# A change to a kernel

A Trainium2 kernel in raw Bass. Each change is traced through the code before it is run; then its result is given, and at the end why.

## The inputs

From the reference program:

~~~python
D_MODEL = 1024
BATCH = 1
SEQ = 256
DEPTH = 2
GRID_W = 64
CTX_LEN = 256
HEAD_DIM = 64
A_HEADS = 8
A_KV_HEADS = 2
A_WINDOW = 128
A_BLOCK = 128
B_HEADS = 8
NA_ROWS = 8
NA_COLS = 16
QA_W = A_HEADS * HEAD_DIM
KVA_W = A_KV_HEADS * HEAD_DIM
QKVB_W = B_HEADS * HEAD_DIM
EVEN_SPLITS = (QA_W, QA_W + KVA_W, QA_W + 2 * KVA_W, QA_W + 2 * KVA_W + QKVB_W, QA_W + 2 * KVA_W + 2 * QKVB_W)
EVEN_IN = QA_W + 2 * KVA_W + 3 * QKVB_W
EVEN_OUT = (A_HEADS + B_HEADS) * HEAD_DIM
C_HEADS = 16
C_Q_RANK = 384
C_KV_RANK = 256
C_NOPE = 64
C_ROPE = 32
C_V = 64
C_IN = C_Q_RANK + C_KV_RANK + C_ROPE
C_OUT = C_HEADS * C_V
Q_BLOCK = 128
D_FF = 4 * D_MODEL
N_EVEN = (DEPTH + 1) // 2
N_ODD = DEPTH // 2
ROPE_THETA = 10000.0
NORM_EPS = 1e-6
NEG_INF = -1e30
DEPTH_2 = 1
EPS = 1e-6
DN_HEADS = 4
DN_DK = 128
DN_DV = 128
DN_KEY = DN_HEADS * DN_DK
DN_VAL = DN_HEADS * DN_DV
DN_CONV = 3
CHUNK = 64
SC_WIDTH = 512
SC_CONV = 3
FN_GROUPS = 4
FN_GROUP_DIM = 128
N_BRANCH = 3
def setup_inputs(seed=0):
    out = dict(first_inputs(seed))
    for name, value in second_inputs(seed + 1).items():
        if name != "x":
            out[name + "_2"] = value
    return out
def setup_inputs(seed=0):
    import zlib
    import numpy as np
    out = dict(_drawn_inputs(seed))
    spreads = {}
    factors = {'norm_mix': 6.616,
     'a_q_norm': 8.0,
     'a_k_norm': 8.0,
     'a_sink': 8.0,
     'b_q_norm': 8.0,
     'b_k_norm': 8.0,
     'b_rpb': 8.0,
     'o_qa_norm': 8.0,
     'o_kva_norm': 6.375,
     'o_qn_nope': 8.0,
     'o_qn_rope': 8.0,
     'o_kn_nope': 8.0,
     'o_kn_rope': 8.0,
     'ctx_2': 52.552,
     'c_ctx_2': 64.0,
     'b_mod_2': 4.518,
     'norm1_g_2': 8.0,
     'dn_a_log_2': 3.57,
     'dn_dt_bias_2': 2.796,
     'dn_onorm_g_2': 200.0,
     'b_gate_2': 22.071,
     'norm2_g_2': 64.0,
     'final_g_2': 28.005,
     'w_fn_out_2': 5.574}
    for name, (base, spread) in spreads.items():
        noise = np.random.default_rng([zlib.crc32(name.encode()), seed]).standard_normal(out[name].shape)
        drawn = base * np.exp(spread * noise) if base else spread * noise
        out[name] = jnp.asarray(drawn.astype(out[name].dtype))
    for name, factor in factors.items():
        out[name] = (out[name] * factor).astype(out[name].dtype)
    return out
~~~

## The kernel

This version passes the check below. Parts that the changes do not touch are left out, as marked.

~~~python
from contextlib import ExitStack
import numpy as np
import concourse.bass as bass
from concourse import mybir
F32 = mybir.dt.float32
F32R = mybir.dt.float32r
ALU = mybir.AluOpType
ACT = mybir.ActivationFunctionType
AX = mybir.AxisListType
P = 128
D = 1024
DC = D // P
LAT = 256
TOK = 512
SLOT = 4096
RING = 3
ARENA = 24300
GRID = 64
HD = 64
EVEN_HEADS = 16
MLA_HEADS = 16
MLA_QK = 96
# ... lines 23 to 31 left out
PARTS = 3
# ... lines 33 to 35 left out
ADA_WIDE = 32
STRIP = 32
def columns(sizes):
    at, out = 0, {}
# ... lines 40 to 50 left out
SHARED, N_SHARED = columns([("ident", P), ("ones", P), ("eps", 1), ("fold", ADA_WIDE)])
C0, N_C0 = columns([("avg", STRIP), ("spread", P), ("rot", P), ("cos", LAT), ("sin", LAT), ("window", 2 * LAT), ("near", 2 * LAT)])
C1, N_C1 = columns([("avg", STRIP), ("spread", P), ("avg96", STRIP), ("spread96", MLA_QK), ("mean_kr", STRIP), ("rot96", MLA_QK), ("cos96", LAT), ("sin96", LAT)])
C2, N_C2 = columns([("until0", P), ("until1", P), ("off0", P), ("off1", P), ("offT0", P), ("offT1", P),
# ... lines 55 to 72 left out
def const_arrays():
# ... lines 74 to 78 left out
    shared[:, SHARED["fold"]] = np.tile(np.eye(ADA_WIDE), (P // ADA_WIDE, 1))
    c0 = np.zeros((P, N_C0), np.float32)
    strip, spread = np.arange(STRIP)[None, :], (i % STRIP == j // HD).astype(np.float32)
# ... lines 82 to 119 left out
WEIGHTS = {
    "ada0": (D, 512, 12), "ada1": (D, 512, 12), "ada2": (D, 512, 12),
    "even_in": (D, 512, 4), "even_in_a": (D, 256, 1), "even_out": (D, 512, 2),
    "mlp_up0": (D, 512, 8), "mlp_down0": (D, 512, 8),
    "odd_in": (D, 512, 1), "odd_in_b": (D, 160, 1), "uq": (Q_RANK, 768, 2), "ukv": (KV_RANK, 1024, 2),
    "odd_out": (D, 512, 2), "mlp_up1": (D, 512, 8), "mlp_down1": (D, 512, 8),
    "in2": (D, 512, 8), "in2_ba": (D, STRIP, 1),
# ... lines 127 to 133 stand in the diff
            return ctx.enter_context(nc.sbuf_tensor(name, [P, *shape], F32))
        sems = {}
        def sem(name):
            if name not in sems:
                sems[name] = ctx.enter_context(nc.semaphore(name))
            return sems[name]
        slab_at = -(-nc.sbuf_base // 32) * 32
        slab = sb("slab", DC * TOK + ARENA)
# ... lines 142 to 147 left out
        consts = sb("consts", N_C2)
# ... lines 149 to 164 left out
        fold = shared[:, SHARED["fold"]]
# ... lines 166 to 175 left out
        def carve():
            at = [0]
            def take(*shape):
                n = int(np.prod(shape))
                a = arena[:, at[0]:at[0] + n]
                at[0] += n
                assert at[0] <= ARENA
                if len(shape) == 1:
                    return a
                if len(shape) == 2:
                    return a.rearrange("p (a b) -> p a b", b=shape[1])
                return a.rearrange("p (a b c) -> p a b c", b=shape[1], c=shape[2])
            return take
        take = carve()
        near = take(8, 2 * LAT)
# ... lines 191 to 197 stand in the diff
        k1h = take(MLA_HEADS, TOK)
        v1 = take(4, D)
        cq = take(3, LAT)
# ... lines 201 to 206 stand in the diff
        def split_tensor(name, *shape, at=None):
            n = int(np.prod(shape))
            if at is None:
                at = placed[0]
                placed[0] += n
            assert at + n <= DC * TOK + ARENA
            t = nc.alloc_sbuf_tensor_at(name, [P, *shape], F32R, offset=slab_at + 4 * at)
# ... lines 214 to 219 stand in the diff
        relu_at = placed[0] - DC * TOK
        relu = {"mlp0": arena[:, relu_at:relu_at + 3 * TOK].rearrange("p (a b) -> p a b", b=TOK),
                "ffn": sq.rearrange("p a b -> p (a b)").rearrange("p (a b) -> p a b", b=LAT)}
        relu["mlp1"] = relu["mlp0"]
        HID = {}
        for name, chunks, width in (("mlp0", 8, TOK), ("mlp1", 16, LAT), ("ffn", FF2 // P, LAT)):
            first = placed[0] + (0 if name == "ffn" else 3 * TOK)
            HID[name] = [split_tensor(f"{name}_hidden_{part}", chunks, width, at=first + n * chunks * width)
# ... lines 228 to 237 left out
        take = carve()
# ... lines 239 to 267 left out
        Xb, VN, KD, BV, S = ([work[:, (2 * n + d) * 512:(2 * n + d + 1) * 512] for d in range(2)] for n in range(5))
        take = carve()
# ... lines 270 to 282 left out
        def filled(eng, tag):
            b, _, n = groups[tag]
            eng.wait_ge(psum_filled[b], n + 1)
        def drained(eng, tag):
            b, n, _ = groups[tag]
            eng.wait_ge(psum_drained[b], n + 1)
        def bank(tag):
            return banks[groups[tag][0]]
        def free(tag):
            return psum_drained[groups[tag][0]]
        def columns512(a):
            return a.rearrange("p a b -> p (a b)").rearrange("p (k c) -> p k c", c=512)
        def even_units():
            units = []
# ... lines 297 to 316 left out
        def odd_units():
            units = []
            for pair in range(MLA_HEADS // 2 * 2):
                t = pair % 2
                for hd in (pair // 2 * 2, pair // 2 * 2 + 1):
                    rows = slice((hd % 2) * HD, (hd % 2) * HD + HD)
                    units.append(dict(
                        q=q1[0:MLA_QK, hd, t * P:(t + 1) * P], k=k1h[0:MLA_QK, hd, :], n=TOK, bias=None, sink=None,
                        v=[v1[:, kt, hd * HD:(hd + 1) * HD] for kt in range(4)],
                        c=hd // 2, rows=rows, cols=slice(t * P, (t + 1) * P), last=hd % 2 == 1 and t == 1))
            return units
        ATT = {
            "even": dict(units=even_units(), scale=HD ** -0.5, prob=prob, probT=probT, width=TOK, lag=4),
            "odd": dict(units=odd_units(), scale=MLA_QK ** -0.5, prob=prob1, probT=probT1, width=LAT, lag=4),
        }
        ADA_BATCHES = [[(0, 0, 4)], [(0, 4, 12)], [(1, 0, 10)], [(1, 10, 12), (2, 0, 6)], [(2, 6, 12)]]
        ADA_ORDER = [(batch, n, blk) for batch, runs in enumerate(ADA_BATCHES)
                     for n, lo, hi in runs for blk in range(lo, hi)]
        ADA_SIZES = [sum(hi - lo for _, lo, hi in runs) for runs in ADA_BATCHES]
        ADA_ENDS = [sum(ADA_SIZES[:batch + 1]) for batch in range(len(ADA_BATCHES))]
        ADA_START, ADA_ATT = 4, 18
        ada_steps = [7 * j // 4 for j in range(ADA_ATT)]
        ada_ended = {"even": {ada_steps[ADA_ENDS[batch] - ADA_START - 1]: batch for batch in (1, 2)}, "odd": {0: 3}}
        def even_items():
            return [dict(tag=("even", i), rows=slice(0, P), w=TOK, avg=k0("avg"), spread=k0("spread"),
                         squares=prob, raw=qk[:, i, :],
                         outs=[(slice(0, P), par("gain_even")[:, i:i + 1], qk[:, i, :])]) for i in range(13)]
        def q_items():
            return [dict(tag=("uq", i), rows=slice(0, MLA_QK), w=LAT, avg=k1("avg96")[0:MLA_QK, :], spread=k1("spread96"),
                         squares=prob1, raw=q1[0:MLA_QK, i, :],
                         outs=[(slice(0, MLA_QK), par("gain_q96")[0:MLA_QK, :], q1[0:MLA_QK, i, :])])
                    for i in range(MLA_HEADS)]
        def k_items():
            raws = probT1 + prob1[4:]
            return [dict(tag=("uk", i), rows=slice(0, P), w=TOK, avg=k1("avg"), spread=k1("spread"),
                         squares=prob1, raw=raws[i % RAWS],
                         outs=[(slice(hf * HD, hf * HD + HD), par("gain_kn")[hf * HD:hf * HD + HD, :],
                                k1h[0:HD, 2 * i + hf, :]) for hf in range(2)]) for i in range(8)]
        def kr_items():
            return [dict(tag=("kr", 0), rows=slice(64, 96), w=TOK, mat=k1("mean_kr")[64:96, :],
                         outs=[(slice(64, 96), par("gain_kr")[64:96, :], krope[64:96, :])])]
        RAWS = 5
        ITEMS = {"even": even_items(), "uq": q_items(), "uk": k_items(), "kr": kr_items()}
        ROPE = {
            "even": ([qk[:, c, 0:LAT] for c in range(5)], slice(0, P), k0("rot"), k0("cos"), k0("sin"), rtmp,
                     [("even", c) for c in range(5)]),
            "uq": ([q1[0:MLA_QK, i, :] for i in range(MLA_HEADS)], slice(0, MLA_QK), k1("rot96")[0:MLA_QK, :],
                   k1("cos96"), k1("sin96"), rtmp1, [("uq", i) for i in range(MLA_HEADS)]),
            "kr": ([krope[64:96, 0:LAT]], slice(64, 96), k1("rot96")[64:96, 64:96],
                   k1("cos96"), k1("sin96"), rtmp1, [("kr", 0)]),
# ... lines 367 to 373 left out
        def _(pe):
            mm = nc.tensor.matmul
            def open_group(tag, which=None):
                if which is None:
                    g = opened[0]
                    opened[0] += 1
                    b, n = g % MAIN_BANKS, g // MAIN_BANKS
                else:
                    b = SIDE_BANKS + which % 2
                    n = sum(1 for t in groups.values() if t[0] == b)
                groups[tag] = (b, n, n)
                if which is not None:
                    groups[tag] = (b, n, closed[which % 2])
                if n:
                    pe.wait_ge(psum_drained[b], n)
                return banks[b]
# ... lines 390 to 392 left out
            def close(ins, tag):
                if groups[tag][0] >= SIDE_BANKS:
                    closed[groups[tag][0] - SIDE_BANKS] += 1
                ins.then_inc(psum_filled[groups[tag][0]], 1)
            def take_block(name, blk):
# ... lines 398 to 400 left out
                rows, cols, _ = WEIGHTS[name]
# ... lines 402 to 405 left out
            def product(tag, kc, lhsT, rhs, rows=slice(0, P), width=TOK, before=None, idle=0):
                b = open_group(tag)
                keep_busy(b, idle)
                for k in range(kc):
                    if before:
                        before(k)
                    last = mm(b[rows, 0:width], lhsT(k), rhs(k), start=k == 0, stop=k == kc - 1)
                close(last, tag)
            def linear(name, act, width, before=None, tag=None, blocks=None, only=None):
                rows, cols, nb = WEIGHTS[name]
                m = 0
                for blk in blocks or range(nb):
                    w = take_block(name, blk)
                    for mi in range(cols // P):
                        t = (tag or name, m)
                        product(t, rows // P, lambda k: w[:, k, mi * P:(mi + 1) * P], act, width=width,
                                before=before if m == 0 else None)
                        m += 1
                    release_block(t)
# ... lines 425 to 436 left out
            def split_linear(name, blocks, hi, lo, width, tag, before=None, lead=False, after=None, idle=(0, 0)):
                rows, cols, _ = WEIGHTS[name]
# ... lines 439 to 447 left out
                for blk in blocks:
# ... lines 449 to 466 left out
                    for mi in range(m - first, cols // P):
# ... lines 468 to 471 left out
                        for k0 in range(0, kc, PART):
                            n = min(PART, kc - k0)
                            q = next_part((mi * kc + k0) * P, n * P, t)
                            for k in range(k0, k0 + n):
                                last = triple(b, q, k0, k, m)
# ... lines 477 to 485 left out
            def ada_block():
                batch, n, blk = ADA_ORDER[ada[0]]
# ... lines 488 to 492 left out
                if at == 0 and batch:
                    pe.wait_ge(sem("ada_copied"), batch)
                window = slice(ADA_WIDE - SIDES - row, 2 * ADA_WIDE - SIDES - row)
                for k in range(DC):
                    strip = slice(k % 4 * ADA_WIDE, (k % 4 + 1) * ADA_WIDE)
# ... lines 498 to 502 left out
            def ada_fold(batch):
                pe.wait_ge(sem("ada_copied"), batch + 1)
# ... lines 505 to 509 left out
            def norm(name, width, fill=True, idle=0):
                t = (name, "ss")
                b = open_group(t)
                keep_busy(b, idle)
                pe.wait_ge(sem(f"{name}_added"), DC - 2)
                mm(b[:, 0:width], ones, sq_sum[:, 0:width], start=True, stop=False)
                if fill:
                    ada_block()
                pe.wait_ge(sem(f"{name}_sq"), DC)
                close(mm(b[:, 0:width], ones, sq[:, (DC - 1) % 2, 0:width], start=False, stop=True), t)
            def mean_of(name, i):
                it = ITEMS[name][i]
                pe.wait_ge(sem(f"{name}_sq"), i + 1)
                t = (name, "mean", i)
                b = open_group(t, which=i)
                close(mm(b[it["rows"], 0:it["w"]], it["mat"], sq[it["rows"], i % 2, 0:it["w"]],
                         start=True, stop=True), t)
# ... lines 527 to 535 left out
            def spread_of(name, g, first=0, count=4, aside=False):
                pe.wait_ge(sem(f"{name}_inverse"), g + 1)
                for i in range(4 * g + first, min(4 * g + first + count, len(ITEMS[name]))):
                    it, strip = ITEMS[name][i], slice(i % 4 * STRIP, (i % 4 + 1) * STRIP)
                    t = (name, "spread", i)
                    b = open_group(t, which=i if aside else None)
                    close(mm(b[it["rows"], 0:it["w"]], it["spread"][strip, :], root[strip, g % 2, 0:it["w"]],
                             start=True, stop=True), t)
            def rope(name, i):
                acts, rows, swap, _, _, _, src = ROPE[name]
                pe.wait_ge(sem(f"{name}_scaled"), src[i][1] + 1)
                t = (name, "rot", i)
                b = open_group(t)
                close(mm(b[rows, 0:LAT], swap, acts[i], start=True, stop=True), t)
            def attention(name, v_tags, idle=0):
                a = ATT[name]
                units, n = a["units"], len(a["units"]) // 2
# ... lines 553 to 558 stand in the diff
                        for u, t in zip(pair, tags):
                            b = open_group(t)
                            close(mm(b[:, 0:u["n"]], u["q"], u["k"], start=True, stop=True), t)
                    if lag <= p < n + lag:
                        for j in (2 * (p - lag), 2 * (p - lag) + 1):
                            u = units[j]
                            t = (name, "t", j)
                            pe.wait_ge(sem(f"{name}_p"), j + 1)
                            b = open_group(t)
# ... lines 568 to 597 left out
            def mlp(n, width, idle):
                hi, lo = HID[f"mlp{n}"]
                keep = HIDDEN_CHUNKS[f"mlp{n}"]
                def up(q):
                    split_linear(f"mlp_up{n}", [2 * q, 2 * q + 1], lambda k: h_hi[:, k, 0:width],
                                 lambda k: h_lo[:, k, 0:width], width, lambda m: (f"mlp_up{n}", 8 * q + m),
                                 (lambda k, m: pe.wait_ge(sem(f"mlp{n}_h"), k + 1) if m == 0 else None) if q == 0
                                 else None, lead=q == 0, idle=idle)
# ... lines 606 to 629 left out
            def h_high(k):
# ... lines 631 to 633 left out
            split_linear("even_in", range(3), h_high, h_low, TOK, lambda m: ("even", m),
                         lambda k, m: pe.wait_ge(sem("mix0_h"), k + 1) if m == 0 else None, lead=True, after=even_steps,
# ... lines 636 to 651 left out
            for p in range(4):
# ... lines 653 to 666 left out
                if p == 0:
                    drained(pe, ("va", 0))
                    b = open_group(("va", 1), which=0)
# ... lines 670 to 672 left out
                    close(ins, ("va", 1))
                if p < 2:
                    spread_of("even", 2, 2 * p, 2, aside=True)
                if p == 2:
                    spread_of("even", 3, aside=True)
# ... lines 678 to 685 stand in the diff
            ada_block()
            pe.wait_ge(sem("c1_in"), 16)
            w = take_block("odd_in", 0)
            for i in range(3):
                product(("cq", i), DC, lambda k: w[:, k, i * P:(i + 1) * P], lambda k: h[:, k, 0:LAT], width=LAT,
                        before=h_ready("mix1") if i == 0 else None, idle=8 if i == 0 else 0)
            product(("ckv", 0), DC, lambda k: w[:, k, 384:512], lambda k: h[:, k, :])
            release_block(("ckv", 0))
            w = take_block("odd_in_b", 0)
            product(("ckv", 1), DC, lambda k: w[:, k, 0:P], lambda k: h[:, k, :])
            in_b = stream[-1]
            ada_block()
            for name, n, width in (("cq", 3, LAT), ("ckv", 2, TOK)):
                t = (name, "ss")
                b = open_group(t, which=n)
                for i in range(n):
                    pe.wait_ge(sem(f"{name}_sq"), i + 1)
                    ins = mm(b[:, 0:width], ones, sq[:, i % 2, 0:width], start=i == 0, stop=i == n - 1)
# ... lines 704 to 712 stand in the diff
                entry = stream[-1]
                for hi in range(8):
                    i = blk * 8 + hi
                    if i == 3:
                        ada_block()
                    product(("uq", i), 3, lambda k: w[:, k, hi * MLA_QK:(hi + 1) * MLA_QK], lambda k: cq[:, k, :],
# ... lines 719 to 724 stand in the diff
                        spread_of("uq", i // 4 - 1, 0, 2)
                    if i >= 8 and i % 4 == 0:
                        spread_of("uq", i // 4 - 2, 2, 2)
                    if i >= 9:
                        rope("uq", i - 9)
            rope("kr", 0)
# ... lines 731 to 747 left out
            release_block(("uk", 7))
# ... lines 749 to 751 left out
            for t in range(4):
                for half in range(2):
                    product(("uv", 2 * t + half), 2, lambda k: ckv[:, k, t * P:(t + 1) * P],
                            lambda k: w[:, k, half * 512:(half + 1) * 512])
                if t == 0:
# ... lines 757 to 767 stand in the diff
                   lambda k: drained(pe, ("odd", "o", k)))
            norm("mlp1", LAT, idle=4)
            mlp(1, LAT, (8, 4))
            norm("mix2", TOK, idle=6)
            pe.wait_ge(sem("c2_in"), 16)
            def gates_tokens_first():
                b = open_group(("ba", "tokens"))
                drained(pe, ("ba", "strips"))
# ... lines 776 to 791 left out
            for k in range(DC):
                pe.wait_ge(sem("mix2_h"), k + 1)
                strip = slice(k % 4 * STRIP, (k % 4 + 1) * STRIP)
# ... lines 795 to 803 left out
            def branch(blk, tag, i):
                if i == 0:
                    block_of[tag] = take_block("in2", blk)
                w = block_of[tag]
                if tag == "fu":
                    product((tag, i), DC, lambda k: h[:, k, i * P:(i + 1) * P], lambda k: w[:, k, :])
                else:
                    product((tag, i), DC, lambda k: w[:, k, i * P:(i + 1) * P], lambda k: h[:, k, 0:LAT], width=LAT)
                if i == (1 if tag == "fu" else 3):
                    release_block((tag, i))
# ... lines 814 to 867 left out
            for n in range(8):
                t, d = divmod(n, 2)
# ... lines 870 to 882 stand in the diff
            for t in range(4):
                turned(("a", t), Amat[:, t, :], 0, ("A_ready", t + 1))
# ... lines 885 to 931 left out
            split_linear("gate", range(6), lambda k: gate_hi[:, k, :], lambda k: gate_lo[:, k, :], LAT,
                         lambda m: ("gate", m), lambda k, m: pe.wait_ge(sem("gate_in"), k + 1) if m == 0 else None,
                         lead=True, after=gate_steps, idle=(14, 2))
# ... lines 935 to 937 left out
            linear("o2", lambda k: merged[:, k, :], LAT, lambda k: pe.wait_ge(sem("merged_ready"), k + 1))
            norm("ffn", LAT, False)
            split_linear("ffn_in", range(11), lambda k: h_hi[:, k, 0:LAT], lambda k: h_lo[:, k, 0:LAT], LAT,
                         lambda m: ("ffn_in", m), lambda k, m: pe.wait_ge(sem("ffn_h"), k + 1) if m == 0 else None,
                         lead=True, idle=(8, 2))
            split_linear("ffn_out", range(8), lambda k: HID["ffn"][0][:, k, :], lambda k: HID["ffn"][1][:, k, :], LAT,
                         lambda m: ("ffn_out", m), lambda k, m: pe.wait_ge(sem("ffn_hid"), k + 1) if m == 0 else None)
# ... lines 945 to 952 left out
        def raw_part(q):
            n, at, size, _ = parts[q]
# ... lines 955 to 957 left out
        PART_END = {p[3]: q for q, p in enumerate(parts) if isinstance(p[3], tuple)}
        def parts_before(name):
            return max(q for q, p in enumerate(parts) if stream[p[0]][0] == name) + 1
# ... lines 961 to 973 left out
        def _(sp):
# ... lines 975 to 977 left out
            for n, (name, blk, tag) in enumerate(stream):
                if n >= RING:
                    last = stream[n - RING][2]
                    if isinstance(last, int):
                        sp.wait_ge(sem("w_lo_ready"), last)
                    elif last[0] == "ada_used":
                        sp.wait_ge(sem("ada_used"), last[1])
                    else:
                        filled(sp, last)
                rows, cols, _ = WEIGHTS[name]
# ... lines 988 to 995 left out
        def _(act):
# ... lines 997 to 1006 left out
            def norm(name, width, chunk_ready, shift, presplit=0, late=0):
                A(warm[:, :], eps, ACT.Sqrt)
                for c in range(DC):
                    if c == 5 and presplit:
                        split_until(split[0] + presplit)
                    chunk_ready(act, c)
                    if c >= 3:
                        act.wait_ge(sem(f"{name}_added"), c - 2)
                    dst = sq[:, c % 2, 0:width] if c else sq_sum[:, 0:width]
                    A(dst, x[:, c, 0:width], ACT.Square).then_inc(sem(f"{name}_sq"), 1)
                split_until(split[0] + late)
                t = (name, "ss")
                filled(act, t)
                A(root[:, 0, 0:width], bank(t)[:, 0:width], ACT.Sqrt, bias=eps, scale=1.0 / D).then_inc(free(t), 1)
                if shift is not None:
                    norm_shift(name, width, *shift)
# ... lines 1023 to 1029 left out
            def ada_copy(batch):
                act.wait_ge(sem("ada_used"), ADA_ENDS[batch])
                if batch:
                    filled(act, ("adaT", batch - 1))
                A(ada_row, banks[ADA_BANK][:, :], ACT.Copy).then_inc(sem("ada_copied"), 1)
            def group_root(name, g):
                t = (name, "mean", g)
                items = ITEMS[name][4 * g:4 * g + 4]
                rows, w = slice(0, len(items) * STRIP), items[0]["w"]
# ... lines 1039 to 1042 left out
            def item_raw(name, i):
                it = ITEMS[name][i]
                if i % 4 == 0 and i:
                    group_root(name, i // 4 - 1)
                filled(act, it["tag"])
                A(it["squares"][i % 4][it["rows"], 0:it["w"]], bank(it["tag"])[it["rows"], 0:it["w"]], ACT.Square)\
                    .then_inc(sem(f"{name}_sq"), 1)
                if name == "uk" and i >= RAWS:
                    act.wait_ge(sem("uk_scaled"), i - RAWS + 1)
                A(it["raw"], bank(it["tag"])[it["rows"], 0:it["w"]], ACT.Copy).then_inc(free(it["tag"]), 1)
            def item_square(name, i):
                it = ITEMS[name][i]
                filled(act, it["tag"])
                if i >= 2:
# ... lines 1057 to 1067 left out
            def copy_out(tag, dst, width=TOK):
                filled(act, tag)
                A(dst, bank(tag)[:, 0:width], ACT.Copy).then_inc(free(tag), 1)
            split = [0]
            def split_until(end):
                while split[0] < end:
                    q = split[0]
                    split[0] += 1
                    n = parts[q][0]
                    if q < PARTS:
                        act.wait_ge(sem(f"first_in{q}"), 16)
                    else:
                        act.wait_ge(weights_in[n % RING], 16 * (n // RING + 1))
                    part_free(act, q)
                    A(split_part(w_hi, q), raw_part(q), ACT.Copy).then_inc(sem("w_hi_ready"), 1)
# ... lines 1083 to 1089 left out
            def mlp(name, width, func, end):
# ... lines 1091 to 1093 left out
                def high(f):
# ... lines 1095 to 1097 left out
                    A(HID[name][0][:, f % keep, :], relu[name][:, f % 3, 0:width], ACT.Copy).then_inc(sem(f"{name}_hidhi"), 1)
                for step, i in mlp_groups(name):
# ... lines 1100 to 1110 left out
                    if i % 8 == 7 or i == total - 1:
                        if name == "ffn":
                            split_until(min(end, PART_END[up_tags(name, i)[1]] + PARTS))
                        high(i)
                split_until(end)
            def attention(name):
                a = ATT[name]
# ... lines 1118 to 1124 stand in the diff
                        u = units[i]
                        t = (name, "s", i)
# ... lines 1127 to 1134 left out
                    if lag <= i < n + lag:
                        j = i - lag
                        t = (name, "t", j)
                        filled(act, t)
                        if j >= nprobT:
# ... lines 1140 to 1145 stand in the diff
            split_until(PARTS)
            split_norm("mix0", TOK, 0, 0)
            for i in range(13):
                if i == 6:
                    load(consts[:, N_C0:N_C0 + N_C1], dram["c1"], "c1_in")
                split_until(PART_END[("even", i)] + PARTS)
                item_raw("even", i)
            split_until(PART_END[("va", 0)] + PARTS)
            group_root("even", 3)
            copy_out(("va", 0), prob[4])
            split_until(PART_END[("vb", 3)])
            filled(act, ("va", 1))
            A(v0[:, :, 512:640], bank(("va", 1))[:, :].rearrange("p (t c) -> p t c", c=P), ACT.Copy)\
                .then_inc(free(("va", 1)), 1)
            split_until(PART_END[("vb", 3)] + 1)
            for t in (0, 2):
                copy_out(("vb", t), v0[:, t, 0:512])
# ... lines 1163 to 1169 stand in the diff
            filled(act, ("cq", 2))
            act.dma_start(x[:, :, LAT:TOK], dram["ctx2"]).then_inc(sem("ctx2_in"), 16)
# ... lines 1172 to 1178 left out
                    A(sq[:, i % 2, 0:width], bank((name, i))[:, 0:width], ACT.Square).then_inc(sem(f"{name}_sq"), 1)
            for at, (name, width, rank) in enumerate((("cq", LAT, Q_RANK), ("ckv", TOK, KV_RANK))):
# ... lines 1181 to 1186 stand in the diff
            filled(act, ("kr", "mean", 0))
            drained(act, ("kr", 0))
# ... lines 1189 to 1203 left out
            act.dma_start(consts[:, 0:N_C2], dram["c2"]).then_inc(sem("c2_in"), 16)
            norm("mlp1", LAT, lambda e, c: drained(e, ("odd_out", c)), None, PARTS)
            split_norm("mlp1", LAT, 1, 24)
            mlp("mlp1", LAT, ACT.Relu, parts_before("mlp_down1"))
            def mix2_ready(e, c):
                drained(e, ("mlp_down1", 24 + c))
# ... lines 1210 to 1241 left out
            for t in range(4):
                filled(act, ("vt", t))
                A(vtok[t], bank(("vt", t))[:, :].rearrange("p (a b) -> p a b", b=LAT), ACT.Copy).then_inc(free(("vt", t)), 1)
# ... lines 1245 to 1303 left out
            for c in range(DC):
                A(gate_hi[:, c, :], h[:, c, 0:LAT], ACT.Copy).then_inc(sem("gate_in_hi"), 1)
            for i in range(24):
                split_until(PART_END[("gate", i)] + PARTS)
                filled(act, ("gate", i))
                A(gates[:, i, :], bank(("gate", i))[:, 0:LAT], ACT.Sigmoid, bias=par("b_gate")[:, i:i + 1])\
                    .then_inc(free(("gate", i)), 1)
# ... lines 1311 to 1323 left out
                if i in (5, 8, 18):
# ... lines 1325 to 1332 left out
                    A(tail_hi[n], (scx, fnT, onT)[n], ACT.Copy).then_inc(sem("tail_hi"), 1)
# ... lines 1334 to 1336 left out
            norm("ffn", LAT, lambda e, c: drained(e, ("o2", c)), None, PARTS)
            split_norm("ffn", LAT, 2, 24)
            mlp("ffn", LAT, ACT.Silu, parts_before("ffn_out"))
            norm("final", LAT, lambda e, c: drained(e, ("ffn_out", c)), None)
# ... lines 1341 to 1345 left out
        def _(dve):
# ... lines 1347 to 1380 left out
            def residual(name, n, at, width, presplit=0):
                for c in range(DC):
# ... lines 1383 to 1388 stand in the diff
                        ins = V.scalar_tensor_tensor(out=x[:, c, cols], in0=bank(t)[:, cols],
                                                     scalar=mod[n][:, at + c, s:s + 1], in1=x[:, c, cols],
                                                     op0=ALU.mult, op1=ALU.add)
                    ins.then_inc(free(t), 1)
            def group_inverse(name, g):
                items = ITEMS[name][4 * g:4 * g + 4]
                rows = slice(0, len(items) * STRIP)
# ... lines 1396 to 1398 left out
            def group_scale(name, g, first=0, count=4):
                for i in range(4 * g + first, min(4 * g + first + count, len(ITEMS[name]))):
                    it = ITEMS[name][i]
                    t = (name, "spread", i)
                    filled(dve, t)
                    drained(dve, it["tag"])
                    for rows, gain, dst in it["outs"]:
                        V.scalar_tensor_tensor(out=dst, in0=it["raw"][rows, :], scalar=gain,
                                               in1=bank(t)[rows, 0:it["w"]], op0=ALU.mult, op1=ALU.mult)\
                            .then_inc(sem(f"{name}_part"), 1)
                    dve.wait_ge(sem(f"{name}_part"), (i + 1) * len(it["outs"]))
                    V.engine_nop().then_inc(sem(f"{name}_scaled"), 1)
                    V.engine_nop().then_inc(free(t), 1)
# ... lines 1412 to 1423 left out
            def rope(name, i):
                acts, rows, _, cos, sin, tmp, src = ROPE[name]
# ... lines 1426 to 1431 left out
            def attention(name):
                a = ATT[name]
# ... lines 1434 to 1442 stand in the diff
                        link(V.scalar_tensor_tensor(out=near[:, hd, :], in0=near[:, hd, :], scalar=HD ** 0.5,
                                                    in1=k0("near"), op0=ALU.mult, op1=ALU.add))
                    if i < n:
                        u = units[i]
# ... lines 1447 to 1462 left out
                    if 1 <= i < n + 1:
                        j = i - 1
                        u = units[j]
# ... lines 1466 to 1469 left out
                            link(V.tensor_tensor(stat[:, 2, j:j + 1], stat[:, 2, j:j + 1], stat[:, 3, j:j + 1], ALU.add))
# ... lines 1471 to 1477 stand in the diff
                            .then_inc(free((name, "o", c)), 1)
            split = [0]
            def split_until(end):
                while split[0] < end:
                    q = split[0]
                    split[0] += 1
                    dve.wait_ge(sem("w_hi_ready"), q + 1)
                    part_free(dve, q)
                    V.tensor_tensor(split_part(w_lo, q), raw_part(q), split_part(w_hi, q).bitcast(F32), ALU.subtract)\
                        .then_inc(sem("w_lo_ready"), 1)
# ... lines 1488 to 1556 left out
            for i in range(13):
# ... lines 1558 to 1564 left out
                if i == 12:
                    rope("even", 4)
            split_until(PART_END[("va", 0)] + PARTS)
            group_inverse("even", 3)
            split_until(PART_END[("vb", 3)] + 1)
            group_scale("even", 2)
            group_scale("even", 3)
            for t in (1, 3):
# ... lines 1573 to 1579 stand in the diff
            mlp("mlp0", TOK, parts_before("mlp_down0"), 0)
            ada_gains(1, 0)
# ... lines 1582 to 1598 left out
            for i in range(16):
# ... lines 1600 to 1606 left out
                if i in (3, 7, 10):
                    group_scale("uq", i // 4 + 1, 2, 2)
                if i in (3, 7):
                    group_inverse("uq", i // 4 + 2)
                if i == 11:
                    group_inverse("uk", 0)
                if i in (13, 14):
# ... lines 1614 to 1620 stand in the diff
            norm_root("mlp1", LAT)
            split_norm("mlp1", LAT, 1, 24)
            mlp("mlp1", LAT, parts_before("mlp_down1"), 1)
# ... lines 1624 to 1626 left out
            split_until(split[0] + PARTS)
# ... lines 1628 to 1698 left out
            def short_conv(i):
                filled(dve, ("sx", i))
                drained(dve, ("scc", i))
                V.tensor_tensor(sc_tmp[:, 0, :], bank(("sx", i))[:, 0:LAT], scx[:, i, :], ALU.mult)\
                    .then_inc(free(("sx", i)), 1)
                drained(dve, ("sx", i))
                conv3(sc_tmp[:, 1, :], sc_tmp[:, 0, :], sc_taps[:, i, :], LAT, scaled)
                link(V.tensor_copy(scx[:, i, :], sc_tmp[:, 1, :]))
            def short_gate(i):
                drained(dve, ("sb", i))
# ... lines 1709 to 1861 left out
                                ins = V.tensor_copy(S[d][:, hs(hd)], bank(("S", d, s))[:, hs(hd)])
# ... lines 1863 to 1897 left out
            for at, name in ((8, "sc_out"), (16, "fn_out"), (0, "dn_out")):
                for c in range(DC):
# ... lines 1900 to 1902 left out
                    drained(dve, ("gate", at + c))
# ... lines 1904 to 1921 left out
        def _(pool):
            def rope(name, i):
                acts, rows, _, cos, _, tmp, src = ROPE[name]
# ... lines 1925 to 1977 left out
            for c in range(DC):
                drained(pool, ("sc_out", c))
                drained(pool, ("fn_out", c))
# ... lines 1981 to 1984 left out
def kernel(**inputs):
# ... lines 1986 to 1995 left out
        return np.repeat(column(v), 2, axis=1)
    def pack(w, cols):
        k, n = w.shape
        return w.reshape(k // P, P, n // cols, cols).transpose(2, 1, 0, 3).reshape(n // cols, P, -1)
    def pack_split(w, cols):
        k, n = w.shape
        return w.reshape(k // P, P, n // cols, cols // P, P).transpose(2, 1, 3, 0, 4).reshape(n // cols, P, -1)
    def sides(u, v):
        return np.stack([column(u), column(v)], axis=2).reshape(P, -1)
    order = [hd for c in range(4) for hd in (c, c + 4)]
    e_in = a["e_w_in"][0]
    qa = e_in[:, 0:512].reshape(D, 8, HD)[:, order].reshape(D, 512)
    w = {
        "ada0": pack(a["ada_w"][0], 512), "ada1": pack(a["ada_w"][1], 512), "ada2": pack(a["w_mod_2"][0], 512),
# ... lines 2010 to 2017 stand in the diff
        "odd_out": pack(a["o_w_out"][0], 512),
        "dn_out": pack_split(a["w_dn_out_2"][0], 1024), "sc_out": pack_split(a["w_sc_out_2"][0], 1024),
        "fn_out": pack_split(a["w_fn_out_2"][0], 1024), "gate": pack_split(a["w_gate_2"][0], 512), "o2": pack(a["w_o_2"][0], 512),
        "ffn_in": pack_split(a["w_ffn_in_2"][0].reshape(D, 2, 11, 256).transpose(0, 2, 1, 3).reshape(D, 2 * FF2), 512),
        "ffn_out": pack_split(a["w_ffn_out_2"][0], 128),
    }
    for n in range(2):
        w[f"mlp_up{n}"] = pack_split(a["mlp_w1"][n], 512)
# ... lines 2026 to 2066 left out
~~~

## The check

Each version is built for the chip and then run in the instruction-level simulator with its race detector on. The run must end, and the outputs must be finite and agree with the reference within bounds. A version can fail by a data race, a semaphore race, a deadlock, NaN or inf, wrong values, a read of memory that it has not written, or a refusal by the build. The simulator fills memory that was never written with NaN and refuses most reads of bytes that still belong to an earlier tile.

## Change 1, to the kernel above

~~~diff
--- before.py
+++ after.py
@@ -127,7 +127,7 @@
     "dn_out": (512, 1024, 1), "sc_out": (512, 1024, 1), "fn_out": (512, 1024, 1),
     "gate": (D, 512, 6), "o2": (D, 512, 2), "ffn_in": (D, 512, 11), "ffn_out": (FF2, 128, 8),
 }
-SPLIT = {"even_in", "even_in_a", "mlp_up0", "mlp_down0", "mlp_up1", "mlp_down1", "ffn_in", "ffn_out", "gate", "sc_out", "fn_out", "dn_out"}
+SPLIT = {"even_out", "even_in", "even_in_a", "mlp_up0", "mlp_down0", "mlp_up1", "mlp_down1", "ffn_in", "ffn_out", "gate", "sc_out", "fn_out", "dn_out"}
 def build(nc, dram, out):
     with ExitStack() as ctx:
         def sb(name, *shape):
@@ -191,7 +191,9 @@
         qk = take(13, TOK)
         v0 = take(4, 640)
         prob = [take(TOK) for _ in range(6)]
-        probT = [take(TOK) for _ in range(4)]
+        probT = [take(TOK) for _ in range(3)]
+        assert N_C0 + N_C1 + TOK <= N_C2
+        probT.append(consts[:, N_C0 + N_C1:N_C0 + N_C1 + TOK])
         rtmp = probT[0].rearrange("p (a b) -> p a b", b=LAT)
         take = carve()
         q1 = take(MLA_HEADS, LAT)
@@ -201,6 +203,7 @@
         ckv = take(2, TOK)
         krope = take(TOK)
         prob1 = [take(TOK) for _ in range(5)]
+        kr_rows = prob1[3]
         probT1 = [take(TOK) for _ in range(4)]
         rtmp1 = take(2, LAT)
         placed = [0]
@@ -214,6 +217,7 @@
             return t[:, :, :] if len(shape) == 2 else t[:, :, :, :]
         h_hi = split_tensor("h_hi", DC, TOK)
         h_lo = split_tensor("h_lo", DC, TOK)
+        o_lo = split_tensor("o_lo", DC, TOK, at=DC * TOK + 4096 + TOK)
         parts_at = (DC * TOK + ARENA - 2 * PARTS * PART * P) // 8 * 8
         w_hi = split_tensor("w_hi", PARTS, PART, P, at=parts_at)
         w_lo = split_tensor("w_lo", PARTS, PART, P, at=parts_at + PARTS * PART * P)
@@ -553,6 +557,10 @@
                 lag = a["lag"] // 2
                 nprob, nprobT = len(a["prob"]), len(a["probT"])
                 for p in range(n + lag + 1):
+                    if name == "odd" and 3 <= p < 7:
+                        spread_of("uk", 1, p - 3, 1)
+                    if name == "odd" and p == 8:
+                        pe.wait_ge(sem("uk_scaled"), 8)
                     if p < n:
                         pair = [units[2 * p], units[2 * p + 1]]
                         tags = [(name, "s", 2 * p), (name, "s", 2 * p + 1)]
@@ -678,8 +686,8 @@
             stream[-1][2] = len(parts)
             pe.wait_ge(sem("even_roped"), 5)
             attention("even", [("va", 1)] + [("vb", t) for t in range(4)])
-            linear("even_out", lambda k: h[:, k, :], TOK,
-                   lambda k: drained(pe, ("even", "o", k)))
+            split_linear("even_out", range(2), h_high, lambda k: o_lo[:, k, :], TOK, lambda m: ("even_out", m),
+                         lambda k, m: drained(pe, ("even", "o", k)) if m == 0 else None, lead=True)
             norm("mlp0", TOK)
             mlp(0, TOK, (13, 4))
             norm("mix1", TOK)
@@ -704,9 +712,12 @@
                     if i < n - 1:
                         ins.then_inc(sem(f"{name}_used"), 1)
                 close(ins, t)
-            product(("kr", 0), DC, lambda k: w[:, k, P:P + 32], lambda k: h[:, k, :], rows=slice(64, 96))
-            in_b[2] = ("kr", 0)
-            mean_of("kr", 0)
+            b = open_group(("kr", "strips"))
+            for c in range(DC):
+                strip = slice(c % 4 * STRIP, (c % 4 + 1) * STRIP)
+                ins = mm(b[strip, :], w[:, c, P:P + 32], h[:, c, :], start=c < 4, stop=c >= 4)
+            close(ins, ("kr", "strips"))
+            in_b[2] = ("kr", "strips")
             pe.wait_ge(sem("cq_scaled"), 3)
             for blk in range(2):
                 w = take_block("uq", blk)
@@ -719,6 +730,10 @@
                             rows=slice(0, MLA_QK), width=LAT)
                     if hi == 7:
                         entry[2] = ("uq", i)
+                    if i == 0:
+                        drained(pe, ("kr", "strips"))
+                        product(("kr", 0), 1, lambda k: fold, lambda k: kr_rows, rows=slice(64, 96))
+                        mean_of("kr", 0)
                     if i and i % 4 == 0:
                         means_of("uq", i // 4 - 1)
                     if i >= 7 and i % 4 == 3:
@@ -757,11 +772,9 @@
                     means_of("uk", 1)
                 if t == 1:
                     ada_block()
-                if t >= 2:
-                    spread_of("uk", 1, 2 * (t - 2), 2)
             entry[2] = ("uv", 7)
             pe.wait_ge(sem("uq_roped"), MLA_HEADS)
-            pe.wait_ge(sem("uk_scaled"), 8)
+            pe.wait_ge(sem("uk_scaled"), 4)
             pe.wait_ge(sem("kr_copied"), MLA_HEADS)
             attention("odd", [("uv", i) for i in range(8)])
             linear("odd_out", lambda k: h[:, k, 0:LAT], LAT,
@@ -870,13 +883,13 @@
                 pe.wait_ge(sem("diag"), n + 1)
                 b = open_group(("Gb", d, t))
                 close(mm(b[:, :], ones, diagG[:, d, :], start=True, stop=True), ("Gb", d, t))
+                branch(*((6, "sx") if n < 4 else (4, "sb")), n % 4)
                 if d == 0:
                     heads(("kk", t), lambda hd: kT[:, hd, t * P:(t + 1) * P], lambda hd: kT[:, hd, t * P:(t + 1) * P],
                           which=0)
                     if t < 2:
                         heads(("qk", t), lambda hd: kT[:, hd, t * P:(t + 1) * P],
                               lambda hd: qT[:, hd, t * P:(t + 1) * P], which=1)
-                branch(*((6, "sx") if n < 4 else (4, "sb")), n % 4)
                 if n == 3:
                     ada_block()
             tokens_first("kt", kT, "k_unit")
@@ -1118,7 +1131,7 @@
                 units, n = a["units"], len(a["units"])
                 lag = a["lag"]
                 nprob, nprobT = len(a["prob"]), len(a["probT"])
-                for i in range(n + lag + 1):
+                for i in range(n + lag + 2):
                     if i % 2 == 0 and i // 2 - 1 in ada_ended[name]:
                         ada_copy(ada_ended[name][i // 2 - 1])
                     if i < n:
@@ -1140,6 +1153,12 @@
                             act.wait_ge(sem(f"{name}_pv"), j - nprobT + 1)
                         w = units[j]["n"]
                         A(a["probT"][j % nprobT][:, 0:w], bank(t)[:, 0:w], ACT.Copy).then_inc(free(t), 1)
+                    if name == "even" and n < i <= n + PARTS:
+                        split_until(split[0] + 1)
+                    if name == "even" and i >= lag + 2 and units[i - lag - 2]["last"]:
+                        c = units[i - lag - 2]["c"]
+                        act.wait_ge(sem("even_pv"), i - lag - 1)
+                        A(h_hi[:, c, :], bank(("even", "o", c))[:, :], ACT.Copy).then_inc(sem("even_ohi"), 1)
             norm("mix0", TOK, lambda e, c: e.wait_ge(sem("x_in"), 16), None)
             ada_copy(0)
             load(consts[:, 0:N_C0], dram["c0"], "c0_in")
@@ -1163,7 +1182,10 @@
             filled(act, ("vb", 3))
             load(near[:, :, :], dram["near"], "near_in")
             attention("even")
-            norm("mlp0", TOK, lambda e, c: drained(e, ("even_out", c)), None, PARTS)
+            def even_ready(e, c):
+                split_until(PART_END[("even_out", c)] + PARTS)
+                drained(e, ("even_out", c))
+            norm("mlp0", TOK, even_ready, None, late=1)
             split_norm("mlp0", TOK, 0, 24)
             mlp("mlp0", TOK, ACT.Relu, parts_before("mlp_down0"))
             norm("mix1", TOK, lambda e, c: drained(e, ("mlp_down0", 24 + c)), (1, 0))
@@ -1181,6 +1203,7 @@
                 t = (name, "ss")
                 filled(act, t)
                 A(root[:, at, 0:width], bank(t)[:, 0:width], ACT.Sqrt, bias=eps, scale=1.0 / rank).then_inc(free(t), 1)
+            copy_out(("kr", "strips"), kr_rows)
             item_square("kr", 0)
             drained(act, ("cq", 2))
             item_root("kr", 0)
@@ -1383,6 +1406,8 @@
                     if c == 5 and presplit:
                         split_until(split[0] + presplit)
                     t = (name, c)
+                    if name == "even_out":
+                        split_until(PART_END[t] + PARTS - 1)
                     filled(dve, t)
                     for s in range(width // LAT):
                         cols = slice(s * LAT, (s + 1) * LAT)
@@ -1434,9 +1459,11 @@
                 units, n = a["units"], len(a["units"])
                 sinks = [0]
                 lag = a["lag"]
-                for i in range(n + lag + 2):
+                for i in range(n + lag + 3):
                     if i % 2 == 0 and i // 2 - 3 in ada_ended[name]:
                         ada_bias(ada_ended[name][i // 2 - 3])
+                    if name == "odd" and 6 <= i < 14 and i % 2 == 0:
+                        group_scale("uk", 1, (i - 6) // 2, 1)
                     if name == "even" and 16 <= i < 32 and i % 2 == 0:
                         dve.wait_ge(sem("near_in"), 16)
                         hd = (i - 16) // 2
@@ -1471,7 +1498,15 @@
                         link(V.reciprocal(stat[:, 2, j:j + 1], stat[:, 2, j:j + 1]))
                         pr = a["prob"][j % len(a["prob"])][:, 0:u["n"]]
                         V.tensor_scalar(pr, pr, stat[:, 2, j:j + 1], None, ALU.mult).then_inc(sem(f"{name}_p"), 1)
-                    if i >= lag + 2 and units[i - lag - 2]["last"]:
+                    if name == "even":
+                        if n < i <= n + PARTS:
+                            split_until(split[0] + 1)
+                        if i >= lag + 3 and units[i - lag - 3]["last"]:
+                            c = units[i - lag - 3]["c"]
+                            dve.wait_ge(sem("even_ohi"), c + 1)
+                            V.tensor_tensor(o_lo[:, c, :], bank(("even", "o", c))[:, :], h_hi[:, c, :].bitcast(F32),
+                                            ALU.subtract).then_inc(free(("even", "o", c)), 1)
+                    elif lag + 2 <= i < n + lag + 2 and units[i - lag - 2]["last"]:
                         c = units[i - lag - 2]["c"]
                         dve.wait_ge(sem(f"{name}_pv"), i - lag - 1)
                         V.tensor_copy(h[:, c, 0:a["width"]], bank((name, "o", c))[:, 0:a["width"]])\
@@ -1573,7 +1608,8 @@
                 filled(dve, ("vb", t))
                 V.tensor_copy(v0[:, t, 0:512], bank(("vb", t))[:, :]).then_inc(free(("vb", t)), 1)
             attention("even")
-            residual("even_out", 0, 16, TOK, PARTS)
+            residual("even_out", 0, 16, TOK)
+            split_until(parts_before("even_out") + PARTS)
             ada_gains(0, 1)
             norm_root("mlp0", TOK)
             split_norm("mlp0", TOK, 0, 24)
@@ -1614,7 +1650,6 @@
                     group_scale("uk", 0, 2 * (i - 13), 2)
                 rope("uq", i)
             group_inverse("uk", 1)
-            group_scale("uk", 1)
             attention("odd")
             residual("odd_out", 1, 16, LAT, PARTS)
             ada_gains(1, 1)
@@ -2010,8 +2045,8 @@
         "even_in": np.concatenate([pack_split(np.concatenate([e_in[:, 512:640], qa, e_in[:, 768:1664]], 1), 512),
                                    pack(e_in[:, 1792:2304], 512)]),
         "even_in_a": pack_split(np.concatenate([e_in[:, 1664:1792], e_in[:, 640:768]], 1), 256),
-        "even_out": pack(np.concatenate([a["e_w_out"][0][:512].reshape(8, HD, D)[order].reshape(512, D),
-                                         a["e_w_out"][0][512:]], 0), 512),
+        "even_out": pack_split(np.concatenate([a["e_w_out"][0][:512].reshape(8, HD, D)[order].reshape(512, D),
+                                               a["e_w_out"][0][512:]], 0), 512),
         "odd_in": pack(a["o_w_in"][0][:, :512], 512), "odd_in_b": pack(a["o_w_in"][0][:, 512:], 160),
         "uq": pack(a["o_w_uq"][0], 768),
         "ukv": pack(a["o_w_ukv"][0].reshape(KV_RANK, 16, 2, HD).transpose(0, 2, 1, 3).reshape(KV_RANK, 2048), 1024),
~~~

### Trace

1. Hunks in order.
 - SPLIT gains even_out.
 - probT[3] moves to consts[N_C0+N_C1:+512].
 - kr_rows = prob1[3].
 - o_lo is placed at slab word 4608 past h.
 - PE attention: spread_of("uk",1,p-3,1) for odd p=3..6, and a uk_scaled 8 wait at p=8.
 - even_out becomes split_linear.
 - kr becomes four strips plus a fold after uq 0.
 - The uv loop loses its two uk spreads; the uk_scaled wait drops from 8 to 4.
 - branch() moves ahead of heads().
 - ACT attention runs one trip longer, splits three parts and writes h_hi (even_ohi).
 - ACT mlp0 norm splits per chunk with late=1; ACT copies kr strips.
 - DVE residual splits for even_out; DVE attention scales uk 4..7 at i=6,8,10,12 and writes o_lo. The old group_scale("uk",1) before attention goes.
 - The host packing of even_out changes.

2. Do probT and o_lo have room? The even layout is near 4096, qk to 10752, v0 to 13312, prob to 16384 and three probT to 17920 words. The fourth is in consts past c1, with an assert against N_C2; c2 is loaded there much later. o_lo occupies arena words 4608 to 8704, which is qk[1] to qk[8]. By the packing, these are the q chunks (k is chunk 0 and 9..12). o_lo[c] is written only after the even_pv of chunk c's last unit and then even_ohi, so that chunk's scores are finished if it reads qk[1+c]; the even_units lines are left out. Nothing printed goes wrong here.

3. Does h_hi clash with h? split_tensor starts at slab word 0, so h_hi lies over h. ACT writes it after act.wait_ge(sem("even_pv"), i - lag - 1), the condition DVE used before. DVE then waits even_ohi c+1, subtracts and increments free, so PE's drained("even","o",k) covers both halves. The last trips are ACT i=69 and DVE i=70 for 64 units (lag 4), both indexing unit 63.

4. Can the part splitting deadlock? Let b be even_out's first part, one part per m. ACT and DVE split b..b+2 at i=65..67. In the norm, ACT at c goes to b+c+3 and DVE at c to b+c+2, so DVE at c needs what ACT split at c-1. ACT at c>=3 waits on mlp0_added. The old code already made DVE at c=5 depend on ACT passing that wait, so that sum cannot sit behind the residual on DVE. At the end ACT has b+10 plus late 1, and DVE has b+8+3: both b+11. Closed.

5. kr strips: `mm(b[strip, :], ..., start=c < 4, stop=c >= 4)` opens each 32-partition quadrant once. The Trainium skill's PSUM page says groups in different quadrants of one bank are independent. fold then sums the strips. prob1[3] is next written by uq 3's square, behind ACT's item_square("kr",0), which waits filled(("kr",0)), the reader of kr_rows. Closed.

6. The moved uk scaling: where are the raws? `raws = probT1 + prob1[4:]` and `raw=raws[i % RAWS]` with RAWS 5. Item 4 is in prob1[4], item 5 in probT1[0], item 6 in probT1[1], item 7 in probT1[2]. ATT["odd"] uses prob=prob1 and probT=probT1, the same buffers. Before the change, DVE consumed these raws before attention, and PE held the attention until uk_scaled 8.

7. Trips of odd attention: 32 units, 16 pairs, lag 4. PE now starts with uk_scaled 4. ACT at i=4 copies j=0: `A(a["probT"][j % nprobT][:, 0:w], ...)` writes probT1[0]. Its printed waits are filled(t), and odd_pv only when j>=4. At i=5 it writes probT1[1], at i=6 probT1[2]. DVE reads item 5 from probT1[0] at i=8, item 6 from probT1[1] at i=10, item 7 from probT1[2] at i=12. The raws are already replaced by transposed probabilities. Is prob1[4] safe? Unit 4's probabilities go to prob[4 % 5]; DVE's tensor_scalar rewrites prob1[4] in place at i=5 and item 4 is read at i=6. It is overwritten as well.

8. Does anything order those accesses? For item 6, ACT at i=9 copies j=5 into probT1[5 % 4] = probT1[1]. That copy waits for t 5, which PE issues at p=4 on odd_p 6, and for odd_pv 2. DVE at i=10 begins with group_scale("uk",1,2,1), reading probT1[1] after filled of spread 6. PE issues spread 6 at the head of p=5, before any use of probT j=5: the loop bound n+lag+1 puts pv for units 4 and 5 at p=5, after that spread. DVE at i=9 handles j=8, needing ACT's exp 8, and the odd_pv 4 wait for chunk 0; neither reaches ACT's j=5 copy. The exp 9 result is needed only later in DVE i=10.

9. Could the reverse order be enforced? ACT's j=5 copy would have to wait for uk_scaled 7 or for something after DVE's read. Its exp 9 needs at most DVE's work at i=9, before the read. uk_scaled 8 is waited on only by PE at p=8. Nothing orders the ACT write and the DVE read of probT1[1]. Item 7 repeats this: the j=6 copy at ACT i=10 against DVE's read at i=12, where DVE i=11 covers only exp 10, which precedes the copy in ACT's trip. The exp lines are left out, but a wait there on the scaling is not shown by any printed line.

10. Do the spreads stall PE? Spread 5 and later reuse main banks that DVE frees at the start of its even trips, which does not wait for later PE work. No cycle appears in the printed lines, so the run should reach the conflicting trips.

11. The moved branch() call changes PE issue order only, and opens main groups ahead of the side groups. Its consumers are largely left out.

12. Weighing: the overwritten key raws make values wrong on every schedule, but that would show only at comparison. The race detector would meet the unordered ACT write and DVE read of probT1[1] during the run, earlier. The forecast is a data race in odd attention, with wrong values as the alternative should the detector see an order in left-out lines.

Verdict before the run: it fails with a data race (chance of passing: 4 in 100).

### Result

The version failed with a data race.

~~~text
RaceCondition: Single-core race (core 0)
READ(slab) without proper synchronization with prior op WRITE(slab) which is Activation instruction #534, but this READ is only synchronized with Activation instructions through #531.
Prior Instruction I-12421 : ACT Activation wait:S[odd_pv]>=2 out=[dt.float32@slab_set+25856:[[28396, 128], [1, 512]]] in=[dt.float32@bank1_set:[[512, 128], [1, 512]], 0, 1, 0] func=ActivationFunctionType.Copy  update:S[psum_drained1]++1
Current Instruction I-15875 : DVE TensorScalarPtr wait:S[psum_drained1]>=60 out=[dt.float32@slab_set+14336:[[28396, 64], [1, 512]]] in=[dt.float32@slab_set+25856:[[28396, 64], [1, 512]], dt.float32@params_set+443:[[542, 64], [1, 1]], dt.float32@bank2_set:[[512, 64], [1, 512]]] op0=AluOpType.mult reverse0=False op1=AluOpType.mult reverse1=False apply_transpose=False is_tensor_scalar_addr=False is_scalar_tensor_tensor=True is_tensor_tensor_scan=False negate_second_output=False  update:S[uk_part]++1
~~~

## Trying a fix

Steps 7 to 9 found it: Activation #534 is the copy of unit 5 into probT1[1] (slab word 25856, odd_pv>=2), and the DVE read is item 6's scaling into head 12. Items 4 to 7 need raws that odd attention never writes.

~~~diff
--- before.py
+++ after.py
@@ -352,7 +352,7 @@
                     for i in range(MLA_HEADS)]
         def k_items():
-            raws = probT1 + prob1[4:]
+            raws = probT1 + [consts[:, n * TOK:(n + 1) * TOK] for n in range(3)] + [probT[3]]
             return [dict(tag=("uk", i), rows=slice(0, P), w=TOK, avg=k1("avg"), spread=k1("spread"),
-                         squares=prob1, raw=raws[i % RAWS],
+                         squares=prob1, raw=raws[i],
                          outs=[(slice(hf * HD, hf * HD + HD), par("gain_kn")[hf * HD:hf * HD + HD, :],
                                 k1h[0:HD, 2 * i + hf, :]) for hf in range(2)]) for i in range(8)]
~~~

Items 4 to 7 move into consts: three raws take 1536 of c0's 1824 columns, idle after even attention, and one takes the tail past c1. The c2 load comes after odd attention, whose ACT waits follow DVE's scaling. Items 0 to 3 stay in probT1, covered by uk_scaled 4, and ACT's RAWS wait is kept. The remaining risk is a left-out user of c0's columns or a later hidden fault, which seems less likely than a pass. Chance of passing: 85 in 100.

The patched version gave wrong values.

~~~text
output 0 (1, 256, 1024): relative error 1.092e+00 (under 2e-2 is asked for); farthest at (0, 53, 434): 119.97921752929688 for -197.7614288330078
~~~

### A second try, on top of the first

The first fault is gone: no race is reported and the run ends, but output 0 is off by 1.092, so another fault now shows. Raws are only half of a late scaling. `spread_of("uk", 1, p - 3, 1)` also reads `root[strip, 1, 0:512]` at p=3 to 6, four trips into odd attention, whereas uv trips 2 and 3 read it before. In between, ACT at i=2 runs ada_copy(3), which writes ada_row; likely that scratch shares root's bytes, or a left-out reader still needs c0's columns. An ordered overwrite raises no race. A repair must finish these reads before attention and leave c0 alone: the moved spreads, scaling and waits return to their places, as do the raws. The even_out split, kr strips and earlier branch() stay.

~~~diff
--- before.py
+++ after.py
@@ -352,7 +352,7 @@
                     for i in range(MLA_HEADS)]
         def k_items():
-            raws = probT1 + [consts[:, n * TOK:(n + 1) * TOK] for n in range(3)] + [probT[3]]
+            raws = probT1 + prob1[4:]
             return [dict(tag=("uk", i), rows=slice(0, P), w=TOK, avg=k1("avg"), spread=k1("spread"),
-                         squares=prob1, raw=raws[i],
+                         squares=prob1, raw=raws[i % RAWS],
                          outs=[(slice(hf * HD, hf * HD + HD), par("gain_kn")[hf * HD:hf * HD + HD, :],
                                 k1h[0:HD, 2 * i + hf, :]) for hf in range(2)]) for i in range(8)]
@@ -558,8 +558,4 @@
                 nprob, nprobT = len(a["prob"]), len(a["probT"])
                 for p in range(n + lag + 1):
-                    if name == "odd" and 3 <= p < 7:
-                        spread_of("uk", 1, p - 3, 1)
-                    if name == "odd" and p == 8:
-                        pe.wait_ge(sem("uk_scaled"), 8)
                     if p < n:
                         pair = [units[2 * p], units[2 * p + 1]]
@@ -773,7 +769,9 @@
                 if t == 1:
                     ada_block()
+                if t >= 2:
+                    spread_of("uk", 1, 2 * (t - 2), 2)
             entry[2] = ("uv", 7)
             pe.wait_ge(sem("uq_roped"), MLA_HEADS)
-            pe.wait_ge(sem("uk_scaled"), 4)
+            pe.wait_ge(sem("uk_scaled"), 8)
             pe.wait_ge(sem("kr_copied"), MLA_HEADS)
             attention("odd", [("uv", i) for i in range(8)])
@@ -1463,6 +1461,4 @@
                     if i % 2 == 0 and i // 2 - 3 in ada_ended[name]:
                         ada_bias(ada_ended[name][i // 2 - 3])
-                    if name == "odd" and 6 <= i < 14 and i % 2 == 0:
-                        group_scale("uk", 1, (i - 6) // 2, 1)
                     if name == "even" and 16 <= i < 32 and i % 2 == 0:
                         dve.wait_ge(sem("near_in"), 16)
@@ -1651,4 +1647,5 @@
                 rope("uq", i)
             group_inverse("uk", 1)
+            group_scale("uk", 1)
             attention("odd")
             residual("odd_out", 1, 16, LAT, PARTS)
~~~

All eight key items are scaled before the first odd score, as in the passing version, so neither the raws nor root outlive their buffers, and uk_scaled 8 holds PE until then. The kr strips add one main-bank group, which shifts the rotation but adds no cycle. If the wrong values come from the even_out split or the strips instead, this patch leaves them; the printed arithmetic of both agrees, so a pass is more likely. Chance of passing: 73 in 100.

The patched version passed the check.

The run confirms that with keys 4 to 7 scaled before odd attention the kernel passes; it was not run on a chip. The cure orders more than needed, as heads 8 to 15 serve from pair 8, and gives up that overlap. Whether ada_row or c0's columns spoiled the first try is a guess at left-out lines. "never writes" and "must finish these reads before attention" are too strong: a write ordered after the read would do.

## Why change 1 failed

The rule is that a read must be ordered against the other writes of its bytes; it comes from the message, and the overwriting comes from the code. Before the change, `group_scale("uk", 1)` stood ahead of `attention("odd")`, and PE waited for uk_scaled 8 before the first score.

A chip would be harmed (not run): by the read of item 6, DVE has waited for odd_pv 4, hence for ACT's j = 1 copy into the same buffer, so the raw key is already gone.

The first try removed that race and still gave wrong values, so new raws alone were not enough. The second rule is that a delayed step must find every operand intact, the inverse in root as well as the raw key; an overwrite that is in order raises no race and may be seen only in the values. Likely ada_copy(3) falls on root's bytes, but ada_row's place is left out, and c0's columns are not excluded. The last patch took back both the late reads and the new raws, so its pass cannot tell the two apart.

The trace in hindsight. The forecast was right. Steps 6 to 9 decided it, down to the very pair reported; the item 7 pair in step 9 was not reported. Step 3's "64 units" and step 4's "one part per m" rest on left-out lines (even_units, PART), as does step 10's reuse of banks (MAIN_BANKS); steps 9 and 11 note theirs. The patched version keeps the even_out split, the kr strips and the earlier branch(), and passes, so the doubts about them are settled for that run. The trace followed the raws alone: no step asks whether root stays intact until the late spreads, or what ada_copy(3) at ACT i=2 writes. The wrong values of the first try show that something beyond the reported race was wrong in that version, either in the change or in the try's own new raws.

To carry over. When a change moves a consumer later, into a phase that reuses scratch buffers, list every buffer that each delayed step reads, the small operands included, and check that every later writer of that buffer is ordered after the read.
